# A change to a kernel

A Trainium2 kernel in Tile for eight cores. Each change is traced through the code before it is run; then its result is given, and at the end why.

## The inputs

From the reference program:

~~~python
D_MODEL = 2048
BATCH = 1
SEQ = 256
DEPTH = 1
CHUNK = 64
GLA_HEADS = 4
GLA_V = D_MODEL // 2
GLA_DV = GLA_V // GLA_HEADS
GLA_DK = GLA_DV // 2
GLA_QK = GLA_HEADS * GLA_DK
GLA_LOWRANK = 16
GLA_TAU = 16.0
CONV_WIDTH = D_MODEL // 2
CONV_K = 3
D_FF = 11 * D_MODEL // 4
EPS = 1e-6
SPLITS = (GLA_QK, GLA_QK, GLA_V, GLA_V, GLA_LOWRANK,
          CONV_WIDTH, CONV_WIDTH, CONV_WIDTH, D_MODEL, D_MODEL)
N_IN = sum(SPLITS)
kernel_name = "hybrid_gla_shortconv_convffn_adaln"
_drawn_inputs = setup_float32
def setup_float32(seed: int = 0) -> dict:
    key = jax.random.key(0)
    ks = jax.random.split(key, 16)
    nrm = lambda k, shape, scale: jax.random.normal(k, shape, jnp.float32) * scale
    return {
        "x": nrm(ks[0], (BATCH, SEQ, D_MODEL), 1.0),
        "c": nrm(ks[1], (BATCH, D_MODEL), 1.0),
        "w_ada": nrm(ks[2], (DEPTH, D_MODEL, 6 * D_MODEL), 0.5 * D_MODEL ** -0.5),
        "b_ada": nrm(ks[3], (DEPTH, 6 * D_MODEL), 0.01),
        "norm_g": 1.0 + nrm(ks[4], (DEPTH, 4, D_MODEL), 0.05),
        "w_in": nrm(ks[5], (DEPTH, D_MODEL, N_IN), D_MODEL ** -0.5),
        "w_a2": nrm(ks[6], (DEPTH, GLA_LOWRANK, GLA_QK), GLA_LOWRANK ** -0.5),
        "b_a2": nrm(ks[7], (DEPTH, GLA_QK), 0.1),
        "gla_norm_g": 1.0 + nrm(ks[8], (DEPTH, GLA_DV), 0.05),
        "w_out_gla": nrm(ks[9], (DEPTH, GLA_V, D_MODEL), GLA_V ** -0.5),
        "conv_mix_w": nrm(ks[10], (DEPTH, CONV_K, CONV_WIDTH), 0.5),
        "w_out_conv": nrm(ks[11], (DEPTH, CONV_WIDTH, D_MODEL), CONV_WIDTH ** -0.5),
        "w_o": nrm(ks[12], (DEPTH, D_MODEL, D_MODEL), D_MODEL ** -0.5),
        "w_up": nrm(ks[13], (DEPTH, D_MODEL, 2 * D_FF), D_MODEL ** -0.5),
        "ffn_conv_w": nrm(ks[14], (DEPTH, CONV_K, D_FF), 0.5),
        "w_down": nrm(ks[15], (DEPTH, D_FF, D_MODEL), D_FF ** -0.5),
    }
def setup_float32(seed=0):
    import zlib
    import numpy as np
    out = dict(_drawn_inputs(seed))
    spreads = {}
    factors = {'b_ada': 3.39, 'b_a2': 7.13, 'gla_norm_g': 7.474}
    for name, (base, spread) in spreads.items():
        noise = np.random.default_rng([zlib.crc32(name.encode()), seed]).standard_normal(out[name].shape)
        drawn = base * np.exp(spread * noise) if base else spread * noise
        out[name] = __import__('jax').numpy.asarray(drawn.astype(out[name].dtype))
    for name, factor in factors.items():
        out[name] = (out[name] * factor).astype(out[name].dtype)
    return out
def setup_inputs():
    return {k: jnp.asarray(v).astype(jnp.bfloat16) for k, v in setup_float32(0).items()}
~~~

## The kernel

This version passes the check below. Parts that the changes do not touch are left out, as marked.

~~~python
import numpy as np
import ml_dtypes
from concourse import bass, mybir
from concourse.expressions import smax
AF = mybir.ActivationFunctionType
OP = mybir.AluOpType
BF = mybir.dt.bfloat16
F32 = mybir.dt.float32
ET = mybir.EngineType
EIGHT = ("core_a", "core_b", "hbm")
G = [list(range(8))]
EPS = 1e-6
QS = 128.0 ** -0.25
def input_shard_spec():
    return {
        "w_out_gla": (None, None, EIGHT),
        "w_out_conv": (None, None, EIGHT),
        "w_o": (None, EIGHT, None),
        "w_down": (None, EIGHT, None),
        "ffn_conv_w": (None, None, EIGHT),
    }
def _consts():
    c = np.zeros((128, 393), np.float32)
    c[:, 0:128] = np.eye(128)
    s = np.arange(128)
    c[:, 128:256] = ((s[:, None] > s[None, :]) & (s[:, None] // 64 == s[None, :] // 64)) / 16.0
    c[:, 256:258] = (s[:, None] // 64 == np.arange(2)[None, :]) / 16.0
    c[:, 258:393] = 8 * (s[:, None] % 16) == np.arange(135)[None, :] - 7
    return c.astype(ml_dtypes.bfloat16)
def kernel(tc, ins, outs):
    nc = tc.nc
    out = outs[0]
    V, A, P, T, SP = nc.vector, nc.scalar, nc.gpsimd, nc.tensor, nc.sync
# ... lines 34 to 40 left out
    pid = SP.partition_id()
# ... lines 42 to 47 left out
    DEP = mybir.DependencyInfo(mybir.DependencyClass.Sync, mybir.DependencyReason.DATA)
    loads = []
    def load(o, i, depth=4, after=None):
        d = SP.dma_start(out=o, in_=i)
        if len(loads) >= depth:
            tc.add_manual_dep(d.ins, loads[-depth].ins.name, DEP, reason="in flight")
        if after is not None:
            tc.add_manual_dep(d.ins, after.ins.name, DEP, reason="yield to an exchange")
        loads.append(d)
        return d
    wada = ins["w_ada"][0].rearrange("(t p) n -> p t n", p=128)
# ... lines 59 to 65 left out
    H = (0, 1)
# ... lines 67 to 72 left out
    ):
        cst = sb.tile([128, 393], BF, name="cst")
        btt = sb.tile([128, 128], F32, name="btt")
        Q = sb.tile([16, 128], BF, name="Q")
        P6 = sb.tile([17, 704], BF, name="P6")
        msk = sb.tile([128, 2], F32, name="msk")
        wa2 = sb.tile([17, 128], BF, name="wa2")
        ones = sb.tile([128, 128], BF, name="ones")
        epsT = sb.tile([128, 1], F32, name="epsT")
# ... lines 82 to 85 left out
        A.dma_start(out=Q[:], in_=ins["c"][0].rearrange("(r p) -> r p", p=128))
        A.dma_start(out=cst[:], in_=cst_d[:])
        A.preload_act_table_set("natural_log_exp_and_others")
        bada = ins["b_ada"][0].rearrange("(j n) -> j n", j=6)
        P.dma_start(out=P6[3:9, 0:256], in_=bada[:, bass.ds(pp * 256, 256)])
        P.dma_start(out=P6[13:17, 0:256], in_=ins["norm_g"][0][:, bass.ds(pp * 256, 256)])
        P.dma_start(out=P6[9:12, 0:256], in_=ins["conv_mix_w"][0][:, bass.ds(tp_ * 256, 256)])
        P.dma_start(out=P6[12:13, 0:256], in_=ins["gla_norm_g"][:, :])
        P.dma_start(out=P6[0:3, :], in_=ins["ffn_conv_w"][0])
        P.dma_start(out=msk[:], in_=msk_d[bass.ds(pp, 1)].rearrange("a p m -> (a p) m"))
        P.dma_start(out=wa2[0:16, :], in_=ins["w_a2"][0][:, bass.ds(jp * 128, 128)])
        P.dma_start(out=wa2[16:17, :], in_=ins["b_a2"][:, bass.ds(jp * 128, 128)])
        P.dma_start(out=btt[:], in_=btt_d[:])
        xt = [sb.tile([128, 2048], BF, name=f"xt{h}", tag=f"xt{h}") for h in H]
        ada1 = sb.tile([128, 16, 2, 256], BF, name="ada1", tag="ada")
        wlr = sb.tile([128, 16, 16], BF, name="wlr")
        wza = sb.tile([128, 16, 2, 256], BF, name="wza", tag="za")
        wzb = sb.tile([128, 16, 2, 256], BF, name="wzb", tag="zb")
        wzc = sb.tile([128, 16, 256], BF, name="wzc", tag="zc")
        wz2, wz3, wz1, wga, wgb = wza[:, :, 0], wza[:, :, 1], wzb[:, :, 0], wzb[:, :, 1], wzc
        wout = sb.tile([128, 2, 8, 256], BF, name="wout", tag="wout")
        wob = sb.tile([128, 2, 2048], BF, name="wob", tag="wob")
        xsb = sb.tile([128, 2, 256], BF, name="xsb")
# ... lines 109 to 114 left out
        def winload(t, off, after=None):
            for k in range(0, 16, 4):
                load(t[:, k : k + 4, :], win[:, k : k + 4, bass.ds(off, 256)])
        qt = trp.tile([128, 16], BF, name="qt", tag="tr")
        T.transpose(qt[:], Q[:], ident[0:16, 0:16])
        cT = sb.tile([128, 16], F32, name="cT")
        ec = sb.tile([128, 16], F32, name="ec")
        sc = sb.tile([128, 16, 1], BF, name="sc")
        dg = sb.tile([128, 2, 3, 128], BF, name="dg")
        def silu_c():
            V.tensor_copy(cT[:], qt[:])
            A.activation(ec[:], cT[:], AF.Exp, scale=-1.0)
            V.tensor_scalar(ec[:], ec[:], 1.0, None, OP.add)
            V.reciprocal(ec[:], ec[:])
            V.tensor_tensor(sc[:, :, 0], cT[:], ec[:], OP.mult)
        pT = sb.tile([128, 6, 17], F32, name="pT")
        gm = sb.tile([128, 2], F32, name="gm")
        cw = sb.tile([128, 2, 3], F32, name="cw")
        def params():
            pt = acc.tile([128, 6, 18], BF, name="pt", tag="acc")
            for b in range(6):
                w = 128 if b < 5 else 64
                T.transpose(pt[0:w, b, 0:17], P6[:, 128 * b : 128 * b + w], ident[0:17, 0:17])
            V.tensor_copy(pT[:, 0:5, :], pt[:, 0:5, 0:17])
            V.tensor_copy(pT[0:64, 5, :], pt[0:64, 5, 0:17])
            V.tensor_scalar(gm[:], pT[:, 0:2, 12], msk[:, 0:1], None, OP.mult)
            V.tensor_scalar(cw[:], pT[:, 0:2, 9:12], msk[:, 1:2], None, OP.mult)
        mg1 = sb.tile([128, 8, 4], F32, name="mg1")
        mg2 = sb.tile([128, 256], F32, name="mg2")
        mgb = sb.tile([128, 8, 4], F32, name="mgb")
        mg3 = sb.tile([128, 256], F32, name="mg3")
        og_all = [sb.tile([128, 8, 2, 128], BF, name=f"oga{h}", tag=f"oga{h}") for h in H]
        ypt = [sb.tile([128, 2048], BF, name=f"ypt{h}") for h in H]
        yr = [sb.tile([128, 2048], BF, name=f"yr{h}", tag=f"yr{h}") for h in H]
        h2g = [sb.tile([128, 8, 2, 128], BF, name=f"h2g{h}") for h in H]
        ypt2 = ypt
        def ag(c, sem, dst, src, pat="R p f -> S p R f", **kw):
            inc = c.remote_dma_broadcast_einops(dst, src, remote_sem=sem, repeat=pat, **kw)
            c.wait_inc(sem, inc, acquire=[dst])
        def a2a(c, sem, dst, src):
            inc = c.remote_dma_broadcast_einops(dst, src, remote_sem=sem, rearrange="R (S t) f -> S (R t) f")
            c.wait_inc(sem, inc, acquire=[dst])
        def warm(n):
            wj = gsp.tile([128, 128], F32, name="wj", tag="gs")
            for _ in range(n):
                T.matmul(wj[:], ident, ident, start=True, stop=True)
        def fold(src, name):
            yp = acc.tile([128, 256], F32, name=f"yp{name}", tag="acc")
            for b in range(8):
                T.matmul(yp[:], cst[:, 265 - b : 393 - b], src[:, 256 * b : 256 * b + 256], start=b == 0, stop=b == 7)
            return yp
        hT = sb.tile([128, 16, 256], BF, name="hT", tag="hT")
        def xstat(h):
            junk = sb.tile([128, 2, 1024], BF, name="junk", tag=("st", "junkb")[h])
            rx = sb.tile([128, 2], F32, name="rx", tag=f"rx{h}")
            r = sb.tile([128, 1], F32, name="rsx", tag=f"rsx{h}")
            A.activation(junk[:, 0, :], xt[h][:, 0:1024], AF.Square, accum_out=rx[:, 0:1])
            V.scalar_tensor_tensor(junk[:, 1, :], xt[h][:, 1024:2048], 1.0, xt[h][:, 1024:2048], OP.mult, OP.mult, accum_out=rx[:, 1:2])
            V.tensor_tensor(r[:], rx[:, 0:1], rx[:, 1:2], OP.add)
            A.activation(r[:], r[:], AF.Ln, scale=1.0 / 2048, bias=epsT[:])
            A.activation(r[:], r[:], AF.Exp, scale=-0.5)
            return r
        def xscale(h, r):
            V.tensor_scalar(xt[h][:], xt[h][:], r[:], None, OP.mult)
        def xpose(h, q):
            tp = acc.tile([128, 4, 128], F32, name="tp", tag="acc")
            for b in range(4):
                c = 512 * q + 128 * b
                T.matmul(tp[:, b, :], xt[h][:, c : c + 128], ident, start=True, stop=True)
            eng = A.copy if q % 2 else V.tensor_copy
            eng(hT[:, 4 * q : 4 * q + 4, 128 * h : 128 * h + 128], tp[:])
# ... lines 186 to 190 left out
        mp = [[(gsp, trp)[j].tile([128, 1], F32, name="mp1", tag=("gs", "tr")[j]) for m in range(2)] for j in range(2)]
        def mv1(g):
            for k in range(4 * g, 4 * g + 4):
                for j in range(2):
                    for m in range(2):
                        mm = T.matmul(mp[j][m][:], ada1[:, k, j, 128 * m : 128 * m + 128], sc[:, k], start=k == 0, stop=k == 15)
            return mm
# ... lines 198 to 210 left out
        ) as cc:
            sems = list(cc.sems)
            def matvec(dst, wt):
                for m in range(2):
                    for k in range(16):
                        T.matmul(dst[:, m : m + 1], wt[:, k, 128 * m : 128 * m + 128], sc[:, k], start=k == 0, stop=k == 15)
            mo1 = sb.tile([128, 2, 2], F32, name="mo1")
            bc1 = sb.tile([128, 2], F32, name="bc1")
# ... lines 219 to 230 left out
        ) as cc:
# ... lines 232 to 248 left out
            ada2 = sb.tile([128, 16, 2, 256], BF, name="ada2", tag="ada")
            ada2b = sb.tile([128, 16, 256], BF, name="ada2b", tag="adab")
# ... lines 251 to 256 left out
            for k in range(16):
# ... lines 258 to 260 left out
                else:
                    (P if k in (4, 10) else V).tensor_scalar(hT[:, k, :], hT[:, k, :], a_s, b_s, OP.mult, OP.add)
            def proj(dst, wt, c0):
                for k in range(16):
                    T.matmul(dst, wt[:, k, c0 : c0 + 128], hT[:, k, :], start=k == 0, stop=k == 15)
            def proj2(wt, name):
                zp = acc.tile([128, 2, 256], F32, name=name, tag="acc")
                for m in range(2):
                    proj(zp[:, m, :], wt, 128 * m)
                return zp
            z1 = sb.tile([128, 2, 256], BF, name="z1")
            z2 = sb.tile([128, 2, 256], BF, name="z2")
            ece = sb.tile([128, 4], F32, name="ece")
            kd = sb.tile([128, 2, 128], BF, name="kd")
            vt = sb.tile([128, 2, 2, 128], BF, name="vt")
            st = sb.tile([128, 4, 256], F32, name="st", tag="st")
            stb = sb.tile([128, 4, 256], BF, name="stb")
            u = sb.tile([128, 2, 258], BF, name="u")
            V.memset(u[:, :, 0:2], 0.0)
            sr = sb.tile([128, 2, 256], BF, name="sr")
            cv = sb.tile([128, 2, 256], F32, name="cv")
            sg = sb.tile([128, 2, 2, 256], F32, name="sg")
            lrT = sb.tile([17, 256], BF, name="lrT")
# ... lines 284 to 287 left out
            S = {}
            def sigmoid(t):
                A.activation(t, t, AF.Ln, bias=1.0)
                A.activation(t, t, AF.Exp, scale=-1.0)
            er = sb.tile([128, 2, 256], F32, name="er")
            lrs = sb.tile([128, 2, 16], BF, name="lrs")
            la1 = sb.tile([128, 2, 128], F32, name="la1")
            la = sb.tile([128, 2, 128], BF, name="la")
            zn = sb.tile([128, 2, 128], F32, name="zn")
            dec = sb.tile([128, 2, 128], BF, name="dec")
            sq = sb.tile([128, 2, 256], BF, name="sq")
            og = sb.tile([128, 2, 256], F32, name="og")
            ro = sb.tile([128, 1, 256], F32, name="ro")
            ogb = sb.tile([128, 2, 256], BF, name="ogb")
            hcs = [slice(0, 128), slice(128, 256)]
            def projs(dst, wt, c0, steps={}, cols=slice(0, 256)):
                for k in range(16):
                    T.matmul(dst, wt[:, k, c0 : c0 + 128], hT[:, k, cols], start=k == 0, stop=k == 15)
                    for f in steps.get(k, ()):
                        f()
            z1p = acc.tile([128, 2, 256], F32, name="z1p", tag="acc")
            ktp = trp.tile([128, 2, 128], F32, name="ktp", tag="tr")
            projs(z1p[:, 1, :], wz1, 128)
            A.activation(z1[:, 1, :], z1p[:, 1, :], AF.Copy, scale=QS)
            for h in H:
                lrp = gsp.tile([128, 16], F32, name="lrp", tag="gs")
# ... lines 314 to 316 left out
            def s_lp():
                lp = gsp.tile([16, 2, 128], F32, name="lp", tag="gs")
                for h in H:
                    T.matmul(lp[:, h, :], lrs[:, h, :], ident, start=True, stop=True)
                V.tensor_copy(lrT[0:16, :], lp[:].rearrange("p h t -> p (h t)"))
            def s_zz():
                zz = gsp.tile([128, 2, 128], F32, name="zz", tag="gs")
                for h in H:
                    T.matmul(zz[:, h, :], lrT[:, 128 * h : 128 * h + 128], wa2[:], start=True, stop=True)
                V.tensor_scalar(zn[:], zz[:], 0.0, None, OP.min)
                V.scalar_tensor_tensor(la1[:], zn[:], 2.0, zz[:], OP.mult, OP.subtract)
                A.activation(la1[:], la1[:], AF.Exp)
                A.activation(la1[:], la1[:], AF.Ln, bias=1.0)
                V.tensor_tensor(la[:], zn[:], la1[:], OP.subtract)
            def s_ktp():
                for h in H:
                    T.matmul(ktp[:, h, :], z1[:, 1, 128 * h : 128 * h + 128], ident, start=True, stop=True)
            def s_sf():
                sf = gsp.tile([128, 260], F32, name="sf", tag="gs")
                T.matmul(sf[:, 0:256], cst[:, 128:256], la[:].rearrange("p h d -> p (h d)"), start=True, stop=True)
                for h in H:
                    T.matmul(sf[:, 256 + 2 * h : 258 + 2 * h], la[:, h, :], cst[:, 256:258], start=True, stop=True)
                A.activation(dec[:], sf[:, 0:256].rearrange("p (h d) -> p h d", h=2), AF.Exp)
                A.activation(ece[:], sf[:, 256:260], AF.Exp)
                V.tensor_tensor(kd[:], ktp[:], dec[:], OP.mult)
            projs(z1p[:, 0, :], wz1, 0, {5: [s_lp], 11: [s_zz], 13: [s_ktp]})
            A.activation(z1[:, 0, :], z1p[:, 0, :], AF.Copy, scale=QS)
            z2p = acc.tile([128, 2, 256], F32, name="z2p", tag="acc")
            projs(z2p[:, 0, :], wz2, 0)
            A.copy(z2[:, 0, :], z2p[:, 0, :])
            projs(z2p[:, 1, :], wz2, 128, {3: [s_sf]})
            A.copy(z2[:, 1, :], z2p[:, 1, :])
            vtp = trp.tile([128, 2, 2, 128], F32, name="vtp", tag="tr")
            def s_vt():
                for h in H:
                    for m in range(2):
                        T.matmul(vtp[:, h, m, :], z2[:, m, 128 * h : 128 * h + 128], ident, start=True, stop=True)
                V.tensor_copy(vt[:, 0], vtp[:, 0])
                A.copy(vt[:, 1], vtp[:, 1])
            def s_state(q):
                h, c = q // 2, q % 2
                p = slice(64 * c, 64 * c + 64)
                sp_ = gsp.tile([128, 256], F32, name="sp_", tag="gs")
                T.matmul(sp_[:], kd[p, h, :], vt[p, h].rearrange("p m d -> p (m d)"), start=True, stop=True)
                if q == 0:
                    V.tensor_copy(st[:, q, :], sp_[:])
                else:
                    V.scalar_tensor_tensor(st[:, q, :], st[:, q - 1, :], ece[:, q : q + 1], sp_[:], OP.mult, OP.add)
                A.copy(stb[:, q, :], st[:, q, :])
            z3p = acc.tile([128, 2, 256], F32, name="z3p", tag="acc")
            op = acc.tile([128, 2, 256], F32, name="op", tag="acc")
            def s_op(q):
                for m in range(2):
                    T.matmul(op[:, m, 64 * q : 64 * q + 64], stb[:, q, 128 * m : 128 * m + 128], z1[:, 0, 64 * q : 64 * q + 64], start=True, stop=True)
            projs(z3p[:, 0, :], wz3, 0, {5: [s_vt], 13: [lambda: s_state(0), lambda: s_state(1)]})
            def s_er(m):
                A.activation(er[:, m, :], z3p[:, m, :], AF.Exp, scale=-1.0)
                sigmoid(er[:, m, :])
            def s_sr(m):
                V.scalar_tensor_tensor(sr[:, m, :], z3p[:, m, :], gm[:, m : m + 1], er[:, m, :], OP.mult, OP.mult)
            projs(z3p[:, 1, :], wz3, 128, {3: [lambda: s_state(2)], 6: [lambda: s_state(3), lambda: s_er(0)], 9: [lambda: s_op(0), lambda: s_op(1)]})
            s_er(1)
            s_sr(0)
            V.tensor_tensor(u[:, :, 2:258], z2[:], z3p[:], OP.mult)
            s_sr(1)
            def s_conv():
                cvp = trp.tile([128, 2, 256], F32, name="cvp", tag="tr")
                for m in range(2):
                    for d in range(3):
                        T.matmul(cvp[:, m, :], dg[:, m, d, :], u[:, m, d : d + 256], start=d == 0, stop=d == 2)
                V.scalar_tensor_tensor(cv[:], cvp[:], 1.0 / QS, z1[:], OP.mult, OP.mult)
            def s_sq():
                A.activation(sq[:], op[:], AF.Square)
                V.tensor_tensor(og[:], op[:], sr[:], OP.mult)
            def s_ss():
                ssp = gsp.tile([128, 256], F32, name="ssp", tag="gs")
                for m in range(2):
                    T.matmul(ssp[:], ones[:], sq[:, m, :], start=m == 0, stop=m == 1)
                A.activation(ro[:, 0, :], ssp[:], AF.Ln, scale=1.0 / 256, bias=epsT[:])
                A.activation(ro[:], ro[:], AF.Exp, scale=-0.5)
                for h in H:
                    hc = hcs[h]
                    V.tensor_tensor(og[:, :, hc], og[:, :, hc], ro[:, :, hc].to_broadcast([128, 2, 128]), OP.mult)
                    V.tensor_tensor(ogb[:, :, hc], og[:, :, hc], cv[:, :, hc], OP.add)
                    ag(cc, sems[1 + h], og_all[h][:], ogb[:, :, hc], "R p b t -> S p R b t")
            gpa = acc.tile([128, 2, 256], F32, name="gpa", tag="acc")
            gpb = acc.tile([128, 2, 256], F32, name="gpb", tag="acc")
            projs(gpa[:, 0, :], wga, 0, {0: [lambda: s_op(2), lambda: s_op(3), s_sq], 9: [s_conv], 12: [s_ss]})
            projs(gpa[:, 1, :], wga, 128)
            A.activation(sg[:, 0], gpa[:], AF.Exp, scale=-1.0)
            sigmoid(sg[:, 0])
            def gate_b(h):
                A.activation(sg[:, 1, :, hcs[h]], gpb[:, :, hcs[h]], AF.Exp, scale=-1.0)
                sigmoid(sg[:, 1, :, hcs[h]])
            for m in range(2):
                projs(gpb[:, m, 0:128], wgb, 128 * m, cols=hcs[0])
            gate_b(0)
            projs(gpb[:, 0, 128:256], wgb, 0, cols=hcs[1])
            mT = [sb.tile([128, 2, 128], BF, name=f"mT{h}") for h in H]
            def mixa(h):
                hc = hcs[h]
                for i in range(2):
                    yab = acc.tile([128, 2, 128], F32, name="yab", tag="acc")
                    for m in range(2):
                        for k in range(8):
                            T.matmul(yab[:, m, :], wout[:, i, k, 128 * m : 128 * m + 128], og_all[h][:, 4 * i + k // 2, k % 2, :], start=k == 0, stop=k == 7)
                    V.tensor_tensor(sg[:, i, :, hc], sg[:, i, :, hc], yab[:], OP.mult)
                V.tensor_tensor(mT[h][:], sg[:, 0, :, hc], sg[:, 1, :, hc], OP.add)
            def mixb(h, hooks={}):
                for n in range(4):
                    wp = acc.tile([128, 512], F32, name="wp", tag="acc")
                    for k in range(2):
                        T.matmul(wp[:], mT[h][:, k, :], wob[:, k, 512 * n : 512 * n + 512], start=k == 0, stop=k == 1)
                    if n % 2:
                        V.tensor_copy(ypt[h][:, 512 * n : 512 * n + 512], wp[:])
                    else:
                        A.copy(ypt[h][:, 512 * n : 512 * n + 512], wp[:])
                    if n in hooks:
                        hooks[n]()
                a2a(cc, sems[4 + h], yr[h][:], ypt[h][:])
            x1 = [sb.tile([128, 256], F32, name=f"x1{h}") for h in H]
            def mida(h):
                yp = fold(yr[h], f"y{h}")
                junk = sb.tile([128, 256], BF, name="junk2", tag="junk2")
                ss = sb.tile([128, 1], F32, name=f"ssy{h}")
                A.activation(junk[:], yp[:], AF.Square, accum_out=ss[:])
                S["m", h] = ss, yp
            def rs2(ss, name):
                r = sb.tile([128, 1], F32, name=f"r{name}")
                sp = gsp.tile([128, 1], F32, name=f"sp{name}", tag="gs")
                T.matmul(sp[:], btt[:], ss[:], start=True, stop=True)
                A.activation(r[:], sp[:], AF.Ln, scale=1.0 / 2048, bias=epsT[:])
                A.activation(r[:], r[:], AF.Exp, scale=-0.5)
                return r
            def midq(h):
                S["r", h] = rs2(S["m", h][0], f"y{h}")
            def midr(h):
                V.scalar_tensor_tensor(x1[h][:], S["m", h][1][:], S["r", h][:], mg2[:], OP.mult, OP.mult)
                V.tensor_tensor(x1[h][:], x1[h][:], xsb[:, h, :], OP.add)
            def mids(h):
                junk = sb.tile([128, 256], BF, name="junk2", tag="junk2")
                ss = sb.tile([128, 1], F32, name=f"ssx{h}")
                A.activation(junk[:], x1[h][:], AF.Square, accum_out=ss[:])
                S["x", h] = ss
            def midt(h):
                S["r2", h] = rs2(S["x", h], f"x{h}")
            def midc(h):
                h2 = sb.tile([128, 256], BF, name=f"h2{h}")
                V.tensor_scalar(h2[:], x1[h][:], S["r2", h][:], None, OP.mult)
                tp = trp.tile([128, 2, 128], F32, name="h2p", tag="tr")
                for m in range(2):
                    T.matmul(tp[:, m, :], h2[:, 128 * m : 128 * m + 128], ident, start=True, stop=True)
                h2t = sb.tile([128, 2, 128], BF, name=f"h2t{h}")
                V.tensor_copy(h2t[:].rearrange("p m (b t) -> p m b t", b=8), tp[:].rearrange("p m (t b) -> p m b t", b=8))
                S["h2t", h] = h2t
            def rows(src, n, name):
                hi = sb.tile([128, n, 16], BF, name=f"hi{name}")
                lo = sb.tile([128, n, 16], BF, name=f"lo{name}")
                bc = src.to_broadcast([128, n, 16])
                V.tensor_copy(hi[:], bc)
                V.tensor_tensor(lo[:], bc, hi[:], OP.subtract)
                def go():
                    rp = gsp.tile([16, n, 128], F32, name=f"rp{name}", tag="gs")
                    for i in range(n):
                        T.matmul(rp[:, i, :], hi[:, i, :], ident, start=True, stop=False)
                        T.matmul(rp[:, i, :], lo[:, i, :], ident, start=False, stop=True)
                    mo = sb.tile([16, n, 128], F32, name=f"mo{name}")
                    V.tensor_copy(mo[:], rp[:])
                    return mo
                return go
            wu0 = sb.tile([128, 16, 2, 256], BF, name="wu0", tag="za")
            wug = sb.tile([128, 16, 448], BF, name="wug", tag="zb")
            wuu = sb.tile([128, 16, 448], BF, name="wuu", tag="zc")
            for g in range(2):
                for k in range(0, 16, 4):
                    load(wu0[:, k : k + 4, g, :], wup[:, k : k + 4, bass.ds(pid * 704 + 5632 * g, 256)], depth=3)
            for g, t in enumerate((wug, wuu)):
                for k in range(0, 16, 2):
                    load(t[:, k : k + 2, :], wup[:, k : k + 2, bass.ds(pid * 704 + 5632 * g + 256, 448)], depth=3 + g)
            mpa = gsp.tile([128, 2], F32, name="mpa", tag="gs")
            m2a = sb.tile([128, 2, 1], F32, name="m2a")
            mixa(0)
            projs(gpb[:, 1, 128:256], wgb, 128, cols=hcs[1])
            gate_b(1)
            mixb(0)
            mixa(1)
            matvec(mpa, ad2[0])
            V.tensor_tensor(m2a[:, :, 0], mpa[:], pT[:, 0:2, 5], OP.add)
            V.tensor_tensor(m2a[:, :, 0], m2a[:, :, 0], pT[:, 0:2, 14], OP.mult)
            ra = rows(m2a[:], 2, "a")
            mixb(1)
            moa = ra()
            ag(cc, sems[3], mg2[:], moa[:].rearrange("t n f -> t (n f)"), "R t f -> S (t R) f")
            mida(0)
            midq(0)
            mpb = gsp.tile([128, 2, 2], F32, name="mpb", tag="gs")
            matvec(mpb[:, 0], ad2[1])
            midr(0)
            mids(0)
            matvec(mpb[:, 1], ad2[2])
            m2b = sb.tile([128, 2, 2], F32, name="m2b")
            V.tensor_tensor(m2b[:, 0, :], mpb[:, 0, :], pT[:, 0:2, 6], OP.add)
            V.scalar_tensor_tensor(m2b[:, 1, :], pT[:, 0:2, 7], 1.0, mpb[:, 1, :], OP.add, OP.add)
            V.tensor_tensor(m2b[:, 1, :], m2b[:, 1, :], pT[:, 0:2, 15], OP.mult)
            ag(cc, sems[6], mgb[:], m2b[:].rearrange("p j m -> p (j m)"))
            midt(0)
            mida(1)
            def wdload(n, t, c):
                load(t[:, 0:5, c : c + 512], wdn[0:640, 512 * n : 512 * n + 512].rearrange("(t p) n -> p t n", p=128), depth=4)
                load(t[0:64, 5, c : c + 512], wdn[640:704, 512 * n : 512 * n + 512], depth=4)
            ada3 = sb.tile([128, 16, 256], BF, name="ada3", tag="wout")
            for k in range(0, 16, 4):
                load(ada3[:, k : k + 4, :], wada[:, k : k + 4, bass.ds(pid * 256 + 5 * 2048, 256)], depth=4)
            wda = sb.tile([128, 6, 1024], BF, name="wda", tag="ada")
            wdc = sb.tile([128, 6, 512], BF, name="wdc", tag="adab")
            wdd = sb.tile([128, 6, 512], BF, name="wdd", tag="wob")
            wdload(0, wda, 0)
            wdload(1, wda, 512)
            wdload(2, wdc, 0)
            wdload(3, wdd, 0)
            wd = [wda[:, :, 0:512], wda[:, :, 512:1024], wdc[:], wdd[:]]
            midc(0)
            ag(cc, sems[7], h2g[0][:], S["h2t", 0][:], "R p m f -> S p R m f")
            midq(1)
            midr(1)
            mids(1)
            midt(1)
            midc(1)
            ag(cc, sems[8], h2g[1][:], S["h2t", 1][:], "R p m f -> S p R m f")
            gs = sb.tile([128, 6, 258], BF, name="gs")
            V.memset(gs[:, :, 0:2], 0.0)
            aT = [sb.tile([128, 6, 128], BF, name=f"aT{h}") for h in H]
            fw = pT
            h2mt = sb.tile([128, 16, 256], BF, name="h2m", tag="hT")
            h2m = [h2mt[:, :, 128 * h : 128 * h + 128] for h in H]
            def modulate(h):
                for k in range(16):
                    src = h2g[h][:, :, k % 2, 16 * (k // 2) : 16 * (k // 2) + 16]
                    a_s, b_s = mgb[:, k // 2, 2 + k % 2 : 3 + k % 2], mgb[:, k // 2, k % 2 : k % 2 + 1]
                    dst = h2m[h][:, k, :].rearrange("p (r t) -> p r t", r=8)
                    if k % 4 == 1:
                        A.activation(dst, src, AF.Identity, scale=a_s, bias=b_s)
                    else:
                        (P if k in (4, 10) else V).tensor_scalar(dst, src, a_s, b_s, OP.mult, OP.add)
            def up(dst, wt, col, h):
                for k in range(16):
                    T.matmul(dst, wt[:, k, col : col + 128], h2m[h][:, k, :], start=k == 0, stop=k == 15)
            def upf(f, h):
                gu = acc.tile([128, 2, 128], F32, name="gu", tag="acc")
                w = 128
                if f < 2:
                    up(gu[:, 0, :], wu0[:, :, 0], 128 * f, h)
                    up(gu[:, 1, :], wu0[:, :, 1], 128 * f, h)
                    ug = gu[:, 1, :]
                elif f < 5:
                    up(gu[:, 0, :], wug, 128 * f - 256, h)
                    up(gu[:, 1, :], wuu, 128 * f - 256, h)
                    ug = gu[:, 1, :]
                else:
                    w = 64
                    up(gu[:, 0, :], wt[:].rearrange("p k g f -> p k (g f)"), 0, h)
                    ug = gu[64:128, 0, :]
                A.copy(gs[0:w, f, 2 + 128 * h : 130 + 128 * h], gu[0:w, 0, :])
                cf = sb.tile([128, 128], F32, name="cf", tag="cf", bufs=3)
                A.activation(cf[0:w], gu[0:w, 0, :], AF.Copy, scale=fw[0:w, f, 2:3])
                o = 128 * h
                V.scalar_tensor_tensor(cf[0:w], gs[0:w, f, o + 1 : o + 129], fw[0:w, f, 1:2], cf[0:w], OP.mult, OP.add)
                V.scalar_tensor_tensor(cf[0:w], gs[0:w, f, o : o + 128], fw[0:w, f, 0:1], cf[0:w], OP.mult, OP.add)
                A.activation(cf[0:w], cf[0:w], AF.Gelu_apprx_tanh)
                V.tensor_tensor(aT[h][0:w, f, :], cf[0:w], ug, OP.mult)
            def down(n, h, hooks={}):
                wp = acc.tile([128, 512], F32, name="wp2", tag="acc")
                for k in range(6):
                    T.matmul(wp[:], aT[h][:, k, :], wd[n][:, k, :], start=k == 0, stop=k == 5)
                    if k in hooks:
                        hooks[k]()
                if n % 2:
                    V.tensor_copy(ypt2[h][:, 512 * n : 512 * n + 512], wp[:])
                else:
                    A.copy(ypt2[h][:, 512 * n : 512 * n + 512], wp[:])
            def fina(h):
                yp = fold(yr2[h], f"z{h}")
                S["z", h] = yp
                junk = sb.tile([128, 256], BF, name="junk2", tag="junk2")
                ss = sb.tile([128, 1], F32, name=f"ssz{h}")
                A.activation(junk[:], yp[:], AF.Square, accum_out=ss[:])
                t2 = sb.tile([128, 256], F32, name=f"t2{h}", tag=f"t1{h}")
                V.tensor_tensor(t2[:], yp[:], mg3[:], OP.mult)
                S["fin", h] = ss, t2
            def finb(h):
                ss, t2 = S["fin", h]
                r = sb.tile([128, 1], F32, name=f"rz{h}")
                sp = gsp.tile([128, 1], F32, name=f"spz{h}", tag="gs")
                T.matmul(sp[:], btt[:], ss[:], start=True, stop=True)
                A.activation(r[:], sp[:], AF.Ln, scale=1.0 / 2048, bias=epsT[:])
                A.activation(r[:], r[:], AF.Exp, scale=-0.5)
                of = sb.tile([128, 256], BF, name=f"of{h}")
                V.scalar_tensor_tensor(of[:], t2[:], r[:], x1[h][:], OP.mult, OP.add)
                S["of", h] = of
            def finc(h):
                ag(cc, sems[3 + h], ofg[h][:], S["of", h][:], "R (t b) f -> S (R t) (b f)", sizes={"b": 8})
                for q in range(2):
                    SP.dma_start(out=out[0, 128 * h : 128 * h + 128, 1024 * q : 1024 * q + 1024], in_=ofg[h][:, 1024 * q : 1024 * q + 1024])
            modulate(0)
            upf(0, 0)
            upf(1, 0)
            modulate(1)
            wt = sb.tile([128, 16, 2, 64], BF, name="wt")
            P.tensor_copy(wt[:, :, 0, :], wug[:, :, 384:448])
            P.tensor_copy(wt[:, :, 1, :], wuu[:, :, 384:448])
            for h in H:
                P.memset(aT[h][64:128, 5, :], 0.0)
            for t in (wda, wdc, wdd):
                P.memset(t[64:128, 5, :], 0.0)
            upf(0, 1)
            upf(1, 1)
            for f in range(2, 6):
                upf(f, 0)
        ofg = [sb.tile([128, 2048], BF, name=f"ofg{h}", tag=f"oga{h}") for h in H]
        yr2 = [sb.tile([128, 2048], BF, name=f"yrb{h}", tag=f"xt{h}") for h in H]
        with tc.collective(
            replica_groups=G,
            shared_outs=[mg3[:], yr2[0][:], yr2[1][:], ofg[0][:], ofg[1][:]],
            sems=5,
        ) as cc:
            sems = list(cc.sems)
            mpc = gsp.tile([128, 2], F32, name="mpc", tag="gs")
            matvec(mpc, ada3)
            m3 = sb.tile([128, 2, 1], F32, name="m3")
            V.tensor_tensor(m3[:, :, 0], mpc[:], pT[:, 0:2, 8], OP.add)
            V.tensor_tensor(m3[:, :, 0], m3[:, :, 0], pT[:, 0:2, 16], OP.mult)
            rc = rows(m3[:], 2, "c")
            upf(2, 1)
            upf(3, 1)
            moc = rc()
            ag(cc, sems[0], mg3[:], moc[:].rearrange("t n f -> t (n f)"), "R t f -> S (t R) f")
            for f in range(4, 6):
                upf(f, 1)
            A.preload_act_table_set("natural_log_exp_and_others")
            for n in range(4):
                down(n, 0)
            a2a(cc, sems[1], yr2[0][:], ypt2[0][:])
            down(0, 1)
            down(1, 1)
            fina(0)
            down(2, 1, {2: lambda: finb(0)})
            finc(0)
            for c in range(2):
                wp = acc.tile([128, 256], F32, name="wp3", tag="acc")
                for k in range(6):
                    T.matmul(wp[:], aT[1][:, k, :], wd[3][:, k, 256 * c : 256 * c + 256], start=k == 0, stop=k == 5)
                (V.tensor_copy if c else A.copy)(ypt2[1][:, 1536 + 256 * c : 1792 + 256 * c], wp[:])
            a2a(cc, sems[2], yr2[1][:], ypt2[1][:])
            warm(24)
            fina(1)
            finb(1)
            finc(1)
~~~

## The check

Each version is built for the chip and then run in the instruction-level simulator with its race detector on. The run must end, and the outputs must be finite and agree with the reference within bounds. A version can fail by a data race, a semaphore race, a deadlock, NaN or inf, wrong values, a read of memory that it has not written, or a refusal by the build. The simulator fills memory that was never written with NaN and refuses most reads of bytes that still belong to an earlier tile. Tile gives a tile its slot at its first write; tiles of one tag take their slots in the order in which the code first writes them, while other ready work may be reordered; a deadlock over slots is found when the kernel is built.

## Change 1, to the kernel above

~~~diff
--- before.py
+++ after.py
@@ -341,11 +341,11 @@
                 V.tensor_tensor(kd[:], ktp[:], dec[:], OP.mult)
             projs(z1p[:, 0, :], wz1, 0, {5: [s_lp], 11: [s_zz], 13: [s_ktp]})
             A.activation(z1[:, 0, :], z1p[:, 0, :], AF.Copy, scale=QS)
-            z2p = acc.tile([128, 2, 256], F32, name="z2p", tag="acc")
-            projs(z2p[:, 0, :], wz2, 0)
-            A.copy(z2[:, 0, :], z2p[:, 0, :])
-            projs(z2p[:, 1, :], wz2, 128, {3: [s_sf]})
-            A.copy(z2[:, 1, :], z2p[:, 1, :])
+            z2p = [acc.tile([128, 256], F32, name=f"z2p{m}", tag="acc") for m in range(2)]
+            projs(z2p[0][:], wz2, 0, {13: [s_sf]})
+            A.copy(z2[:, 0, :], z2p[0][:])
+            projs(z2p[1][:], wz2, 128)
+            A.copy(z2[:, 1, :], z2p[1][:])
             vtp = trp.tile([128, 2, 2, 128], F32, name="vtp", tag="tr")
             def s_vt():
                 for h in H:
@@ -363,21 +363,21 @@
                 else:
                     V.scalar_tensor_tensor(st[:, q, :], st[:, q - 1, :], ece[:, q : q + 1], sp_[:], OP.mult, OP.add)
                 A.copy(stb[:, q, :], st[:, q, :])
-            z3p = acc.tile([128, 2, 256], F32, name="z3p", tag="acc")
+            z3p = [acc.tile([128, 256], F32, name=f"z3p{m}", tag="acc") for m in range(2)]
             op = acc.tile([128, 2, 256], F32, name="op", tag="acc")
             def s_op(q):
                 for m in range(2):
                     T.matmul(op[:, m, 64 * q : 64 * q + 64], stb[:, q, 128 * m : 128 * m + 128], z1[:, 0, 64 * q : 64 * q + 64], start=True, stop=True)
-            projs(z3p[:, 0, :], wz3, 0, {5: [s_vt], 13: [lambda: s_state(0), lambda: s_state(1)]})
+            projs(z3p[0][:], wz3, 0, {4: [s_vt], 10: [lambda: s_state(0), lambda: s_state(1)], 15: [lambda: s_state(2)]})
             def s_er(m):
-                A.activation(er[:, m, :], z3p[:, m, :], AF.Exp, scale=-1.0)
+                A.activation(er[:, m, :], z3p[m][:], AF.Exp, scale=-1.0)
                 sigmoid(er[:, m, :])
             def s_sr(m):
-                V.scalar_tensor_tensor(sr[:, m, :], z3p[:, m, :], gm[:, m : m + 1], er[:, m, :], OP.mult, OP.mult)
-            projs(z3p[:, 1, :], wz3, 128, {3: [lambda: s_state(2)], 6: [lambda: s_state(3), lambda: s_er(0)], 9: [lambda: s_op(0), lambda: s_op(1)]})
+                V.tensor_tensor(u[:, m, 2:258], z2[:, m, :], z3p[m][:], OP.mult)
+                V.scalar_tensor_tensor(sr[:, m, :], z3p[m][:], gm[:, m : m + 1], er[:, m, :], OP.mult, OP.mult)
+            projs(z3p[1][:], wz3, 128, {3: [lambda: s_state(3)], 5: [lambda: s_er(0), lambda: s_op(0), lambda: s_op(1)], 12: [lambda: s_op(2), lambda: s_op(3)]})
+            s_sr(0)
             s_er(1)
-            s_sr(0)
-            V.tensor_tensor(u[:, :, 2:258], z2[:], z3p[:], OP.mult)
             s_sr(1)
             def s_conv():
                 cvp = trp.tile([128, 2, 256], F32, name="cvp", tag="tr")
@@ -400,18 +400,19 @@
                     V.tensor_tensor(ogb[:, :, hc], og[:, :, hc], cv[:, :, hc], OP.add)
                     ag(cc, sems[1 + h], og_all[h][:], ogb[:, :, hc], "R p b t -> S p R b t")
             gpa = acc.tile([128, 2, 256], F32, name="gpa", tag="acc")
-            gpb = acc.tile([128, 2, 256], F32, name="gpb", tag="acc")
-            projs(gpa[:, 0, :], wga, 0, {0: [lambda: s_op(2), lambda: s_op(3), s_sq], 9: [s_conv], 12: [s_ss]})
+            gpb = acc.tile([128, 2, 128], F32, name="gpb", tag="acc")
+            projs(gpa[:, 0, :], wga, 0, {0: [s_sq], 5: [s_ss], 9: [s_conv]})
             projs(gpa[:, 1, :], wga, 128)
             A.activation(sg[:, 0], gpa[:], AF.Exp, scale=-1.0)
             sigmoid(sg[:, 0])
-            def gate_b(h):
-                A.activation(sg[:, 1, :, hcs[h]], gpb[:, :, hcs[h]], AF.Exp, scale=-1.0)
+            def gate_b(h, gp):
+                A.activation(sg[:, 1, :, hcs[h]], gp, AF.Exp, scale=-1.0)
                 sigmoid(sg[:, 1, :, hcs[h]])
             for m in range(2):
                 projs(gpb[:, m, 0:128], wgb, 128 * m, cols=hcs[0])
-            gate_b(0)
-            projs(gpb[:, 0, 128:256], wgb, 0, cols=hcs[1])
+            gate_b(0, gpb[:, :, 0:128])
+            gpb1 = trp.tile([128, 2, 128], F32, name="gpb1", tag="tr")
+            projs(gpb1[:, 0, :], wgb, 0, cols=hcs[1])
             mT = [sb.tile([128, 2, 128], BF, name=f"mT{h}") for h in H]
             def mixa(h):
                 hc = hcs[h]
@@ -496,22 +497,19 @@
             mpa = gsp.tile([128, 2], F32, name="mpa", tag="gs")
             m2a = sb.tile([128, 2, 1], F32, name="m2a")
             mixa(0)
-            projs(gpb[:, 1, 128:256], wgb, 128, cols=hcs[1])
-            gate_b(1)
-            mixb(0)
-            mixa(1)
             matvec(mpa, ad2[0])
+            projs(gpb1[:, 1, :], wgb, 128, cols=hcs[1])
+            gate_b(1, gpb1[:])
             V.tensor_tensor(m2a[:, :, 0], mpa[:], pT[:, 0:2, 5], OP.add)
             V.tensor_tensor(m2a[:, :, 0], m2a[:, :, 0], pT[:, 0:2, 14], OP.mult)
             ra = rows(m2a[:], 2, "a")
-            mixb(1)
+            mixb(0)
             moa = ra()
             ag(cc, sems[3], mg2[:], moa[:].rearrange("t n f -> t (n f)"), "R t f -> S (t R) f")
-            mida(0)
-            midq(0)
+            mixa(1)
             mpb = gsp.tile([128, 2, 2], F32, name="mpb", tag="gs")
             matvec(mpb[:, 0], ad2[1])
-            midr(0)
+            mixb(1, {0: lambda: mida(0), 2: lambda: midq(0), 3: lambda: midr(0)})
             mids(0)
             matvec(mpb[:, 1], ad2[2])
             m2b = sb.tile([128, 2, 2], F32, name="m2b")
@@ -520,32 +518,30 @@
             V.tensor_tensor(m2b[:, 1, :], m2b[:, 1, :], pT[:, 0:2, 15], OP.mult)
             ag(cc, sems[6], mgb[:], m2b[:].rearrange("p j m -> p (j m)"))
             midt(0)
+            midc(0)
+            ag(cc, sems[7], h2g[0][:], S["h2t", 0][:], "R p m f -> S p R m f")
             mida(1)
+            midq(1)
+            midr(1)
+            mids(1)
+            midt(1)
             def wdload(n, t, c):
                 load(t[:, 0:5, c : c + 512], wdn[0:640, 512 * n : 512 * n + 512].rearrange("(t p) n -> p t n", p=128), depth=4)
                 load(t[0:64, 5, c : c + 512], wdn[640:704, 512 * n : 512 * n + 512], depth=4)
             ada3 = sb.tile([128, 16, 256], BF, name="ada3", tag="wout")
-            for k in range(0, 16, 4):
-                load(ada3[:, k : k + 4, :], wada[:, k : k + 4, bass.ds(pid * 256 + 5 * 2048, 256)], depth=4)
             wda = sb.tile([128, 6, 1024], BF, name="wda", tag="ada")
             wdc = sb.tile([128, 6, 512], BF, name="wdc", tag="adab")
             wdd = sb.tile([128, 6, 512], BF, name="wdd", tag="wob")
             wdload(0, wda, 0)
             wdload(1, wda, 512)
+            for k in range(0, 16, 4):
+                load(ada3[:, k : k + 4, :], wada[:, k : k + 4, bass.ds(pid * 256 + 5 * 2048, 256)], depth=4)
             wdload(2, wdc, 0)
             wdload(3, wdd, 0)
             wd = [wda[:, :, 0:512], wda[:, :, 512:1024], wdc[:], wdd[:]]
-            midc(0)
-            ag(cc, sems[7], h2g[0][:], S["h2t", 0][:], "R p m f -> S p R m f")
-            midq(1)
-            midr(1)
-            mids(1)
-            midt(1)
-            midc(1)
-            ag(cc, sems[8], h2g[1][:], S["h2t", 1][:], "R p m f -> S p R m f")
             gs = sb.tile([128, 6, 258], BF, name="gs")
             V.memset(gs[:, :, 0:2], 0.0)
-            aT = [sb.tile([128, 6, 128], BF, name=f"aT{h}") for h in H]
+            aT = sb.tile([128, 6, 256], BF, name="aT")
             fw = pT
             h2mt = sb.tile([128, 16, 256], BF, name="h2m", tag="hT")
             h2m = [h2mt[:, :, 128 * h : 128 * h + 128] for h in H]
@@ -563,39 +559,33 @@
                     T.matmul(dst, wt[:, k, col : col + 128], h2m[h][:, k, :], start=k == 0, stop=k == 15)
             def upf(f, h):
                 gu = acc.tile([128, 2, 128], F32, name="gu", tag="acc")
-                w = 128
-                if f < 2:
-                    up(gu[:, 0, :], wu0[:, :, 0], 128 * f, h)
-                    up(gu[:, 1, :], wu0[:, :, 1], 128 * f, h)
-                    ug = gu[:, 1, :]
-                elif f < 5:
-                    up(gu[:, 0, :], wug, 128 * f - 256, h)
-                    up(gu[:, 1, :], wuu, 128 * f - 256, h)
-                    ug = gu[:, 1, :]
-                else:
-                    w = 64
-                    up(gu[:, 0, :], wt[:].rearrange("p k g f -> p k (g f)"), 0, h)
-                    ug = gu[64:128, 0, :]
-                A.copy(gs[0:w, f, 2 + 128 * h : 130 + 128 * h], gu[0:w, 0, :])
-                cf = sb.tile([128, 128], F32, name="cf", tag="cf", bufs=3)
-                A.activation(cf[0:w], gu[0:w, 0, :], AF.Copy, scale=fw[0:w, f, 2:3])
                 o = 128 * h
-                V.scalar_tensor_tensor(cf[0:w], gs[0:w, f, o + 1 : o + 129], fw[0:w, f, 1:2], cf[0:w], OP.mult, OP.add)
-                V.scalar_tensor_tensor(cf[0:w], gs[0:w, f, o : o + 128], fw[0:w, f, 0:1], cf[0:w], OP.mult, OP.add)
+                up(gu[:, 0, :], wu0[:, :, 0], 128 * f, h)
+                up(gu[:, 1, :], wu0[:, :, 1], 128 * f, h)
+                A.copy(gs[:, f, 2 + o : 130 + o], gu[:, 0, :])
+                cf = sb.tile([128, 128], F32, name="cf", tag="cf", bufs=2)
+                A.activation(cf[:], gu[:, 0, :], AF.Copy, scale=fw[:, f, 2:3])
+                V.scalar_tensor_tensor(cf[:], gs[:, f, o + 1 : o + 129], fw[:, f, 1:2], cf[:], OP.mult, OP.add)
+                V.scalar_tensor_tensor(cf[:], gs[:, f, o : o + 128], fw[:, f, 0:1], cf[:], OP.mult, OP.add)
+                A.activation(cf[:], cf[:], AF.Gelu_apprx_tanh)
+                V.tensor_tensor(aT[:, f, o : o + 128], cf[:], gu[:, 1, :], OP.mult)
+            cfw = [sb.tile([128, 256], F32, name=f"cfw{f}") for f in range(4)]
+            def gatef(f, gp, w=128):
+                cf = cfw[f - 2]
+                A.copy(gs[0:w, f, 2:258], gp)
+                A.activation(cf[0:w], gp, AF.Copy, scale=fw[0:w, f, 2:3])
+                V.scalar_tensor_tensor(cf[0:w], gs[0:w, f, 1:257], fw[0:w, f, 1:2], cf[0:w], OP.mult, OP.add)
+                V.scalar_tensor_tensor(cf[0:w], gs[0:w, f, 0:256], fw[0:w, f, 0:1], cf[0:w], OP.mult, OP.add)
                 A.activation(cf[0:w], cf[0:w], AF.Gelu_apprx_tanh)
-                V.tensor_tensor(aT[h][0:w, f, :], cf[0:w], ug, OP.mult)
-            def down(n, h, hooks={}):
+            def down(n, h, c0=0, c1=512):
                 wp = acc.tile([128, 512], F32, name="wp2", tag="acc")
                 for k in range(6):
-                    T.matmul(wp[:], aT[h][:, k, :], wd[n][:, k, :], start=k == 0, stop=k == 5)
-                    if k in hooks:
-                        hooks[k]()
+                    T.matmul(wp[:], aT[:, k, 128 * h : 128 * h + 128], wd[n][:, k, :], start=k == 0, stop=k == 5)
                 if n % 2:
                     V.tensor_copy(ypt2[h][:, 512 * n : 512 * n + 512], wp[:])
                 else:
                     A.copy(ypt2[h][:, 512 * n : 512 * n + 512], wp[:])
-            def fina(h):
-                yp = fold(yr2[h], f"z{h}")
+            def fina(h, yp):
                 S["z", h] = yp
                 junk = sb.tile([128, 256], BF, name="junk2", tag="junk2")
                 ss = sb.tile([128, 1], F32, name=f"ssz{h}")
@@ -613,61 +603,87 @@
                 of = sb.tile([128, 256], BF, name=f"of{h}")
                 V.scalar_tensor_tensor(of[:], t2[:], r[:], x1[h][:], OP.mult, OP.add)
                 S["of", h] = of
-            def finc(h):
-                ag(cc, sems[3 + h], ofg[h][:], S["of", h][:], "R (t b) f -> S (R t) (b f)", sizes={"b": 8})
-                for q in range(2):
-                    SP.dma_start(out=out[0, 128 * h : 128 * h + 128, 1024 * q : 1024 * q + 1024], in_=ofg[h][:, 1024 * q : 1024 * q + 1024])
+            def finc(h, sem):
+                n = len(sem)
+                for q in range(n):
+                    p = slice(128 // n * q, 128 // n * (q + 1))
+                    ag(cc, sem[q], ofg[h][p, :], S["of", h][p, :], "R (t b) f -> S (R t) (b f)", sizes={"b": 8})
+                for q in range(n):
+                    p = slice(128 // n * q, 128 // n * (q + 1))
+                    dst = out[0, 128 * h : 128 * h + 128, :].rearrange("(r s t) n -> s r t n", r=8, s=n)[q]
+                    for c in range(3 - n):
+                        cs = slice(1024 * c, 1024 * c + 1024) if n == 1 else slice(0, 2048)
+                        SP.dma_start(out=dst[:, :, cs], in_=ofg[h][p, cs])
             modulate(0)
+            midc(1)
+            ag(cc, sems[8], h2g[1][:], S["h2t", 1][:], "R p m f -> S p R m f")
+            A.preload_act_table_set("gelu_apprx_tanh_and_others")
             upf(0, 0)
             upf(1, 0)
             modulate(1)
+            upf(0, 1)
+            upf(1, 1)
             wt = sb.tile([128, 16, 2, 64], BF, name="wt")
-            P.tensor_copy(wt[:, :, 0, :], wug[:, :, 384:448])
-            P.tensor_copy(wt[:, :, 1, :], wuu[:, :, 384:448])
-            for h in H:
-                P.memset(aT[h][64:128, 5, :], 0.0)
+            for k in range(0, 16, 4):
+                P.tensor_copy(wt[:, k : k + 4, 0, :], wug[:, k : k + 4, 384:448])
+            P.memset(aT[64:128, 5, :], 0.0)
             for t in (wda, wdc, wdd):
                 P.memset(t[64:128, 5, :], 0.0)
-            upf(0, 1)
-            upf(1, 1)
-            for f in range(2, 6):
-                upf(f, 0)
+            gt = [trp.tile([128, 256], F32, name="gt", tag="tr") for f in range(2)]
+            gt.append(gsp.tile([128, 256], F32, name="gt2", tag="gs"))
+            for k in range(16):
+                for f in range(3):
+                    T.matmul(gt[f][:], wug[:, k, 128 * f : 128 * f + 128], h2mt[:, k, :], start=k == 0, stop=k == 15)
+            for f in range(3):
+                gatef(f + 2, gt[f][:])
+            ut = [acc.tile([128, 256], F32, name="ut", tag="acc") for f in range(4)]
+            def tail(k):
+                T.matmul(ut[3][:], wt[:, k].rearrange("p g f -> p (g f)"), h2mt[:, k, :], start=k == 0, stop=k == 15)
+            for k in range(16):
+                if k % 2 == 0:
+                    P.tensor_copy(wt[:, k : k + 2, 1, :], wuu[:, k : k + 2, 384:448])
+                for f in range(3):
+                    T.matmul(ut[f][:], wuu[:, k, 128 * f : 128 * f + 128], h2mt[:, k, :], start=k == 0, stop=k == 15)
+                if k >= 2:
+                    tail(k - 2)
+            tail(14)
+            tail(15)
+            for f in range(3):
+                V.tensor_tensor(aT[:, f + 2, :], cfw[f][:], ut[f][:], OP.mult)
+            gatef(5, ut[3][0:64, :], 64)
+            V.tensor_tensor(aT[0:64, 5, :], cfw[3][0:64, :], ut[3][64:128, :], OP.mult)
         ofg = [sb.tile([128, 2048], BF, name=f"ofg{h}", tag=f"oga{h}") for h in H]
         yr2 = [sb.tile([128, 2048], BF, name=f"yrb{h}", tag=f"xt{h}") for h in H]
         with tc.collective(
             replica_groups=G,
             shared_outs=[mg3[:], yr2[0][:], yr2[1][:], ofg[0][:], ofg[1][:]],
-            sems=5,
+            sems=7,
         ) as cc:
             sems = list(cc.sems)
+            A.preload_act_table_set("natural_log_exp_and_others")
+            for n in range(2):
+                for h in H:
+                    down(n, h)
             mpc = gsp.tile([128, 2], F32, name="mpc", tag="gs")
             matvec(mpc, ada3)
             m3 = sb.tile([128, 2, 1], F32, name="m3")
             V.tensor_tensor(m3[:, :, 0], mpc[:], pT[:, 0:2, 8], OP.add)
             V.tensor_tensor(m3[:, :, 0], m3[:, :, 0], pT[:, 0:2, 16], OP.mult)
             rc = rows(m3[:], 2, "c")
-            upf(2, 1)
-            upf(3, 1)
+            down(2, 0)
             moc = rc()
             ag(cc, sems[0], mg3[:], moc[:].rearrange("t n f -> t (n f)"), "R t f -> S (t R) f")
-            for f in range(4, 6):
-                upf(f, 1)
-            A.preload_act_table_set("natural_log_exp_and_others")
-            for n in range(4):
-                down(n, 0)
+            down(3, 0)
             a2a(cc, sems[1], yr2[0][:], ypt2[0][:])
-            down(0, 1)
-            down(1, 1)
-            fina(0)
-            down(2, 1, {2: lambda: finb(0)})
-            finc(0)
-            for c in range(2):
-                wp = acc.tile([128, 256], F32, name="wp3", tag="acc")
-                for k in range(6):
-                    T.matmul(wp[:], aT[1][:, k, :], wd[3][:, k, 256 * c : 256 * c + 256], start=k == 0, stop=k == 5)
-                (V.tensor_copy if c else A.copy)(ypt2[1][:, 1536 + 256 * c : 1792 + 256 * c], wp[:])
-            a2a(cc, sems[2], yr2[1][:], ypt2[1][:])
-            warm(24)
-            fina(1)
+            down(2, 1)
+            a2a(cc, sems[2], yr2[1][:, 0:1536], ypt2[1][:, 0:1536])
+            down(3, 1)
+            a2a(cc, sems[3], yr2[1][:, 1536:2048], ypt2[1][:, 1536:2048])
+            warm(4)
+            fina(0, fold(yr2[0], "z0"))
+            warm(4)
+            finb(0)
+            finc(0, sems[4:5])
+            fina(1, fold(yr2[1], "z1"))
             finb(1)
-            finc(1)
+            finc(1, sems[5:7])
~~~

### Trace

1. Hunks in diff order.
 - z2p: one [128,2,256] acc tile becomes two [128,256]. s_sf moves to wz2's first pass, k=13.
 - z3p: split the same way. s_vt, s_state, s_er and s_op get new steps, and u's write moves into s_sr.
 - Gate: gpb shrinks and gpb1 is new in tag "tr". The hooks of the gpa pass change: s_sq at 0, s_ss at 5, s_conv at 9.
 - Middle: matvec(mpa) comes earlier, and mida/midq/midr(0) become hooks of mixb(1). midc(0) and its gather move up, ada3's loads move after wda's.
 - FFN: aT becomes one tile. New cfw, gatef, gt (two in "tr", one in "gs"), ut (four in "acc"), wt copied in pieces. midc(1) moves behind modulate(0).
 - Tail: finc takes a list of semaphores, sems=7, `a2a` of half 1 in two column parts, new order of down.

2. z2p and z3p slots. Could "acc" wait on itself? The pool sizes are among the left-out lines. With four slots, first writes run z1p, z2p0, z2p1, z3p0. Then z3p1 needs z1p's slot, which the two z1 activations release. op (first written at k=5 of the z3p1 pass) needs z2p0's, released by `A.copy(z2[:, 0, :], z2p[0][:])`. gpa needs z2p1's, likewise copied out, and gpb needs z3p0's, released after s_er(0) and s_sr(0). Every release comes earlier in the code than the taker, so no cycle under that size.

3. Moved s_sf. It reads la, ktp and writes dec, ece, kd. la comes from s_zz at z1p k=11 and ktp from s_ktp at k=13, both in the earlier pass over wz1. Closed.

4. State chain. s_vt at k=4 reads z2[:, 0] and z2[:, 1], both copied before the z3p passes. s_state(0), (1) at k=10 read vt, kd, ece; s_state(2) at k=15 reads st[:, 1]; s_state(3) at k=3 of the next pass reads st[:, 2]. s_op(0), (1) at k=5 read stb 0 and 1; s_op(2), (3) at k=12 read stb 2 and 3. All have earlier writers.

5. s_sr. `V.tensor_tensor(u[:, m, 2:258], z2[:, m, :], z3p[m][:], OP.mult)` has one SBUF and one PSUM input, so the Trainium skill's limit of one PSUM tensor input per VectorE instruction holds. s_sr(0) reads er[:, 0], written by s_er(0) at k=5. u[:, 0] and u[:, 1] are both complete before the gpa pass begins.

6. The gpa pass: `projs(gpa[:, 0, :], wga, 0, {0: [s_sq], 5: [s_ss], 9: [s_conv]})`. projs calls the hooks while its Python loop runs, so the trace order is the order of k.
 - k=0: s_sq reads all four quarters of op and writes sq and og from sr.
 - k=5: s_ss writes ssp and ro, then for h=0 `V.tensor_tensor(ogb[:, :, hc], og[:, :, hc], cv[:, :, hc], OP.add)` and ag, then the same for h=1.
 - k=9: s_conv writes cvp and `V.scalar_tensor_tensor(cv[:], cvp[:], 1.0 / QS, z1[:], OP.mult, OP.add)`.
 The last operator should be quoted as the code has it: `OP.mult, OP.mult`.

7. Who writes cv before k=5? The tile is made by `cv = sb.tile([128, 2, 256], F32, name="cv")`, with its own tag. Its only printed writer is s_conv. Before the change the hooks were `9: [s_conv], 12: [s_ss]`, write first. The diff alters the numbers only; the body of s_ss stands as context in the hunk with the read of cv still in it, and s_conv's body is not in the diff. So the read is traced before the only write.

8. Can scheduling put s_conv's write first? Tile derives dependencies from the access history: at the ogb addition, cv has no earlier writer, so no RAW edge exists. The later write to cv follows the read as WAR, which pushes s_conv behind s_ss. The order is therefore fixed the wrong way round. cv has not even been given a slot by a write at that point. Lines 284 to 287 are left out and could touch cv only by an unseen initialisation; no printed line does. Any such initialisation would still leave the convolution branch out of ogb.

9. Remaining places. gs tag in the middle, taken as two slots: mpa, rpa, mpb, spy0, spx0. spy0 takes rpa's slot after mo is copied, spx0 takes spy0's after its Ln activation in earlier code. mixb(1) holds ypy0 from hook 0 to hook 3 while wp tiles turn over the other three acc slots. Its fold waits for yr[0], sent at the end of mixb(0) on every core. No cycle.

10. FFN. gs columns: gatef writes 2:258 and reads 1:257 and 0:256, with 0:2 set by memset. ut[3] starts at tail(0), called at k=2, after pieces 0 and 1 of wt are copied; tail(14), tail(15) follow the last piece. Each interleaved accumulation has its own tile, hence its own bank. `aT[0:64, 5, :]` takes one SBUF input at partition 0 and one PSUM input at 64, so it is not the pair of SBUF inputs in different quadrants of which the Trainium skill warns. Rows 64:128 of aT's slice 5 are zeroed.

11. Tail. sems 0, 1, 2, 3, 4:5, 5:7 fit sems=7. finc with n=2: piece q holds t = 8q to 8q+7 of each core, partitions 64q + 8R + t, matching `"(r s t) n -> s r t n"`. The store pairs a [8,8,2048] DRAM view with a [64,2048] SBUF view; whether the builder takes equal element counts in different shapes is not shown.

12. SBUF grows by 4 × 1024 bytes for cfw less 512 for cf; aT keeps 3072 bytes. The printed tiles, rounded to 32 bytes, come near 206,900 of about 212,800 bytes, but lines are left out of the print.

13. Weighing. The certain fault is step 7: s_ss at k=5 consumes cv, whose writer s_conv comes at k=9, on every schedule and every core. It is met early, before the first gather of og_all. Since cv is unwritten at that read, the forecast is a failure by a read of memory never written. The store shapes and the space total are only possible faults.

Verdict before the run: it reads memory that it has not written, or goes out of bounds (chance of passing: 3 in 100).

### Result

The version read memory that it had not written, or went out of bounds.

~~~text
concourse.bass_interp.WorkerFailure: Worker process crashed during simulation: 1 (exit code 1), 2 (exit code 1), 3 (exit code 1), 4 (exit code 1), 5 (exit code 1), 6 (exit code 1), 7 (exit code 1), 8 (exit code 1)
Worker 1 raised RuntimeError: Attempt to read data for sbuf tensor cv_429 (id: 63) accessed memory that's uninitialized
(The other workers' errors are in this exception's `raised`, and on stderr.)
~~~

## Trying a fix

Step 7 found this fault. The tensor `cv_429` that worker 1 reads uninitialized is the tile `cv`, which `s_ss` reads at k=5 and `s_conv` first writes at k=9. The hook dictionary must trace `s_conv` first; exchanging the two keeps both steps of the change.

~~~diff
--- before.py
+++ after.py
@@ -402,5 +402,5 @@
             gpa = acc.tile([128, 2, 256], F32, name="gpa", tag="acc")
             gpb = acc.tile([128, 2, 128], F32, name="gpb", tag="acc")
-            projs(gpa[:, 0, :], wga, 0, {0: [s_sq], 5: [s_ss], 9: [s_conv]})
+            projs(gpa[:, 0, :], wga, 0, {0: [s_sq], 5: [s_conv], 9: [s_ss]})
             projs(gpa[:, 1, :], wga, 128)
             A.activation(sg[:, 0], gpa[:], AF.Exp, scale=-1.0)
~~~

At k=5 `s_conv` finds `u` and `z1` already written in the trace and fills `cv`, so the addition in `s_ss` at k=9 waits on a real writer. The exchange adds no tile and leaves the counts of matmuls and semaphores alone. The failing version reached simulation, so its allocation was accepted. The remaining risk lies in the split output store, the split exchanges and the rebuilt feed-forward part, none of which this run reached; they read soundly, so passing is likely. Chance of passing: 80 in 100.

The patched version passed the check.

The run confirms that `cv` is now written before `s_ss` reads it, and that the rest of change 1 passes with this order; it was not run on a chip. The patch cures the fault. It gives up the change's place for `s_ss` at k=5, though k=9 is still earlier than the 12 before the change. No other printed place needs the same mending, and no hunk was tested alone.

## Why change 1 failed

The rule that decides the case is the check's ban on reading unwritten memory. Tile takes its dependencies from the access history in code order, so a read traced before the only write gets no writer to wait for, and the write must wait for the read. Before the change `9: [s_conv], 12: [s_ss]` put the write first.

A chip would be harmed too, by the code alone: `ogb` would take whatever bytes lay in `cv`, without the convolution branch, and the gather would send that to every core (not run).

The trace in hindsight. The forecast was right, and step 7 decided it.

Step 6 misquoted s_conv's last operator as `OP.add` within `1.0 / QS, z1[:], OP.mult, OP.add`; the code has `OP.mult, OP.mult`, which the step itself then corrected.

Step 7 said that s_conv's body is not in the diff; its first line, which makes `cvp`, stands there as unchanged context, and of s_ss only the last two lines stand there. Step 11 counted t from 8q to 8q+7 and then gave the partitions as 64q + 8R + t; that formula holds only with t counted from 0 to 7 within the piece.

Steps 2 and 9 guessed the pool sizes, and step 12's total counts the printed tiles. Step 8 left open whether the left-out lines write `cv`; the message settles that no write preceded the read. Step 11's doubt about the store shapes and the space doubt of step 12 are settled by the patched version, which differs from the failing one in the hook line alone.

To carry over. When hooks called inside a tracing loop are renumbered, list for each hook the tiles it reads and writes and confirm that each reader still comes after the writers of the bytes that it needs, because Tile takes the order of the code as the order of the data.
